# A change to a kernel

A Trainium2 kernel in raw Bass for eight cores. Each change is traced through the code before it is run; then its result is given, and at the end why.

## The inputs

From the reference program:

~~~python
D_MODEL = 1024
BATCH = 4
SEQ = 8192
DEPTH = 1
ATTN_HEADS = 8
HEAD_DIM = 64
ATTN_QK_WIDTH = ATTN_HEADS * 2 * HEAD_DIM
ATTN_V_WIDTH = ATTN_HEADS * 2 * HEAD_DIM
ATTN_WIDTH = ATTN_V_WIDTH
CONV_WIDTH = D_MODEL
CONV_K = 3
N_BRANCHES = 2
NUM_BUCKETS = 32
MAX_DISTANCE = 128
Q_BLOCK = 128
DEEPNORM_ALPHA = (2.0 * DEPTH) ** 0.25
DEEPNORM_BETA = (8.0 * DEPTH) ** -0.25
LN_EPS = 1e-5
RMS_EPS = 1e-5
NEG_INF = -1e30
IN_WIDTHS = [ATTN_QK_WIDTH, ATTN_QK_WIDTH, ATTN_V_WIDTH, ATTN_WIDTH,
             CONV_WIDTH, CONV_WIDTH, CONV_WIDTH, CONV_WIDTH]
IN_SPLITS = [int(s) for s in np.cumsum(IN_WIDTHS)[:-1]]
IN_TOTAL = int(sum(IN_WIDTHS))
kernel_name = "hybrid_diffattn_shortconv_gated_merge"
def setup_inputs(seed: int = 0) -> dict:
    key = jax.random.key(seed)
    ks = jax.random.split(key, 24)
    f32 = jnp.float32
    d = D_MODEL
    x = jax.random.normal(ks[0], (BATCH, SEQ, d), f32)
    c = jax.random.normal(ks[1], (BATCH, d), f32)
    w_ada = jax.random.normal(ks[2], (DEPTH, d, 3 * d), f32) * (d ** -0.5) * 0.1
    b_ada = jax.random.normal(ks[3], (DEPTH, 3 * d), f32) * 0.02
    col_scale = [1.0, 1.0, DEEPNORM_BETA, 1.0, 1.0, 1.0, DEEPNORM_BETA, 1.0]
    pieces = [jax.random.normal(kk, (DEPTH, d, wdt), f32) * (d ** -0.5) * sc
              for kk, wdt, sc in zip(jax.random.split(ks[4], len(IN_WIDTHS)), IN_WIDTHS, col_scale)]
    w_in = jnp.concatenate(pieces, axis=-1)
    lambda_q1 = jax.random.normal(ks[5], (DEPTH, HEAD_DIM), f32) * 0.1
    lambda_k1 = jax.random.normal(ks[6], (DEPTH, HEAD_DIM), f32) * 0.1
    lambda_q2 = jax.random.normal(ks[7], (DEPTH, HEAD_DIM), f32) * 0.1
    lambda_k2 = jax.random.normal(ks[8], (DEPTH, HEAD_DIM), f32) * 0.1
    subln_gain = 1.0 + 0.02 * jax.random.normal(ks[9], (DEPTH, 2 * HEAD_DIM), f32)
    rel_bias = jax.random.normal(ks[10], (NUM_BUCKETS, ATTN_HEADS), f32) * 0.3
    conv_w = jax.random.normal(ks[11], (DEPTH, CONV_K, CONV_WIDTH), f32) * (CONV_K ** -0.5)
    w_branch = jax.random.normal(ks[12], (DEPTH, N_BRANCHES, ATTN_WIDTH, d), f32) * (ATTN_WIDTH ** -0.5) * DEEPNORM_BETA
    w_gate = jax.random.normal(ks[13], (DEPTH, d, N_BRANCHES * d), f32) * (d ** -0.5)
    b_gate = jax.random.normal(ks[14], (DEPTH, N_BRANCHES * d), f32) * 0.1
    w_out = jax.random.normal(ks[15], (DEPTH, d, d), f32) * (d ** -0.5) * DEEPNORM_BETA
    ln_gain = 1.0 + 0.02 * jax.random.normal(ks[16], (DEPTH, d), f32)
    ln_bias = 0.02 * jax.random.normal(ks[17], (DEPTH, d), f32)
    return {"x": x, "c": c, "w_ada": w_ada, "b_ada": b_ada, "w_in": w_in,
            "lambda_q1": lambda_q1, "lambda_k1": lambda_k1, "lambda_q2": lambda_q2, "lambda_k2": lambda_k2,
            "subln_gain": subln_gain, "rel_bias": rel_bias, "conv_w": conv_w, "w_branch": w_branch,
            "w_gate": w_gate, "b_gate": b_gate, "w_out": w_out, "ln_gain": ln_gain, "ln_bias": ln_bias}
~~~

## The kernel

This version passes the check below. Parts that the changes do not touch are left out, as marked.

~~~python
import math
from contextlib import ExitStack
import numpy as np
import concourse.bass as bass
import concourse.mybir as mybir
from concourse.bass_utils import run_bass_kernel_spmd
F32 = mybir.dt.float32
BF16 = mybir.dt.bfloat16
ALU = mybir.AluOpType
AF = mybir.ActivationFunctionType
AX = mybir.AxisListType
D = 1024
S = 8192
NCORES = 8
LN_EPS = 1e-5
RMS_EPS = 1e-5
LAMBDA_INIT = 0.8 - 0.6 * math.exp(0.0)
ALPHA = 2.0 ** 0.25
NF = 512
class _Op:
    __slots__ = ("eng", "fn", "dma", "deps", "need", "sem", "val", "prev", "idx")
class Sched:
    NP = 12
# ... lines 24 to 40 left out
    def family(k):
        return (k if isinstance(k, str) else k[0]).rstrip("0123456789")
    def add(self, eng, fn, reads=(), writes=(), dma=False):
        op = _Op()
        op.eng, op.fn, op.dma = eng, fn, dma
        op.need, op.sem, op.val, op.prev = False, None, None, 0
        op.idx = self.n
        self.n += 1
        cand = []
        wset = set(writes)
        for k in reads:
            if k in wset:
                continue
            w = self.lastw.get(k)
            if w is not None:
                cand.append(w)
        for k in wset:
            w = self.lastw.get(k)
            if w is not None:
                cand.append(w)
            cand.extend(self.readers.get(k, ()))
        for k in list(reads) + list(wset):
            if k in self.touched:
                continue
            self.touched.add(k)
            f = self.family(k)
            self.fam.setdefault(f, []).append(k)
            for g in self.alias.get(f, ()):
                for k2 in self.fam.get(g, ()):
                    w = self.lastw.get(k2)
                    if w is not None:
                        cand.append(w)
                    cand.extend(self.readers.get(k2, ()))
        latest = {}
        deps = []
        seen = set()
        for d in cand:
            if id(d) in seen:
                continue
            seen.add(id(d))
            if d.dma:
                deps.append(d)
                continue
            if d.eng == "pe" and eng == "pe" and not dma:
                continue
            cur = latest.get(d.eng)
            if cur is None or d.idx > cur.idx:
                latest[d.eng] = d
        for d in latest.values():
            d.need = True
            deps.append(d)
        op.deps = deps
        for k in wset:
            self.lastw[k] = op
            self.readers[k] = []
        for k in reads:
            if k not in wset:
                self.readers.setdefault(k, []).append(op)
        self.ops.append(op)
        return op
    def dma(self, eng, out, in_, reads=(), writes=()):
        return self.add(eng, lambda e: e.dma_start(out=out, in_=in_), reads, writes, dma=True)
    def _pool(self, q):
        if q not in self.dpool:
            self.dpool[q] = [self.es.enter_context(self.nc.semaphore(f"d_{q}_{i}")) for i in range(self.NP)]
            self.dval[q] = [0] * self.NP
            self.dcnt[q] = 0
        return self.dpool[q]
    def run(self):
        nc = self.nc
        ops, self.ops = self.ops, []
        for op in ops:
            if op.dma:
# ... lines 114 to 116 left out
                slot = i % self.NP
                op.sem = pool[slot]
                op.prev = self.dval[op.eng][slot]
                self.dval[op.eng][slot] += 16
                op.val = self.dval[op.eng][slot]
            elif op.need:
                if op.eng not in self.sem:
                    self.sem[op.eng] = self.es.enter_context(nc.semaphore(f"s_{op.eng}"))
# ... lines 125 to 132 left out
        def mk(e):
            def body(eng):
                waited = sched.waited.setdefault(e, {})
                for op in by.get(e, ()):
                    w = {}
                    for d in op.deps:
# ... lines 139 to 141 left out
                        if k not in w or w[k][1] < d.val:
                            w[k] = (d.sem, d.val)
                    if op.dma and op.prev > 0:
                        k = id(op.sem)
                        if k not in w or w[k][1] < op.prev:
# ... lines 147 to 156 left out
                if e in sched.dpool:
                    for slot, sem in enumerate(sched.dpool[e]):
                        v = sched.dval[e][slot]
                        k = id(sem)
                        if v > 0 and waited.get(k, 0) < v:
                            eng.wait_ge(sem, v)
                            waited[k] = v
            return body
        with nc.Block() as block:
            block.tensor(mk("pe"))
            block.scalar(mk("act"))
            block.vector(mk("dve"))
            block.gpsimd(mk("pool"))
            block.sync(mk("sp"))
class Mem:
    def __init__(self, nc, sc):
        self.nc, self.sc = nc, sc
        self.cur = 0
        self.dead = []
    class Scope:
        def __init__(self, mem):
            self.mem = mem
        def __enter__(self):
            self.es = ExitStack()
            self.base = self.mem.cur
            self.live = []
            return self
        def __exit__(self, *a):
            self.mem.dead += self.live
            self.mem.cur = self.base
            self.es.close()
        def __call__(self, name, shape, dt=F32):
            m = self.mem
            n = 4 if dt == F32 else 2
            for d in shape[1:]:
                n *= d
# ... lines 193 to 196 left out
            for g, a, b in m.dead:
                if a < hi and lo < b:
                    m.sc.alias.setdefault(f, set()).add(g)
            self.live.append((f, lo, hi))
            return self.es.enter_context(m.nc.sbuf_tensor(name, list(shape), dt))
    def scope(self):
        return Mem.Scope(self)
def MM(out, lhsT, rhs, start=True, stop=True):
    return lambda e: e.matmul(out, lhsT, rhs, start=start, stop=stop)
def TR(out, in_, idn):
    return lambda e: e.transpose(out, in_, idn)
def ACTV(out, in_, func, bias=None, scale=None):
    kw = {}
    if bias is not None:
        kw["bias"] = bias
    if scale is not None:
        kw["scale"] = scale
    return lambda e: e.activation(out, in_, func, **kw)
def TT(out, in0, in1, op):
    return lambda e: e.tensor_tensor(out, in0, in1, op)
def TS(out, in0, s1, s2, op0, op1=None):
    if op1 is None:
        return lambda e: e.tensor_scalar(out, in0, s1, None, op0)
    return lambda e: e.tensor_scalar(out, in0, s1, s2, op0, op1)
def STT(out, in0, scalar, in1, op0, op1):
    return lambda e: e.scalar_tensor_tensor(out, in0, scalar, in1, op0, op1)
def CP(out, in_):
    return lambda e: e.tensor_copy(out, in_)
def MSET(out, v):
    return lambda e: e.memset(out, v)
def build_nc():
    nc = bass.Bass("TRN2", target_bir_lowering=False)
    def din(name, shape, dt=F32):
        return nc.dram_tensor(name, list(shape), dt, kind="ExternalInput").ap()
# ... lines 231 to 253 left out
    out = nc.dram_tensor("out", [4096, D], F32, kind="ExternalOutput").ap()
    skind = "Internal"
    kT_scr = nc.dram_tensor("kT_scr", [8, 128, S], BF16, kind=skind).ap()
    v_scr = nc.dram_tensor("v_scr", [8, 128, 64, 130], BF16, kind=skind).ap()
    qT_scr = nc.dram_tensor("qT_scr", [8, 128, 4096], BF16, kind=skind).ap()
    uT_scr = nc.dram_tensor("uT_scr", [8, 128, 8, 512], BF16, kind=skind).ap()
    o_scr = nc.dram_tensor("o_scr", [4096, D], BF16, kind=skind).ap()
    ya_scr = nc.dram_tensor("ya_scr", [8, 128, 8, 512], BF16, kind=skind).ap()
    yc_scr = nc.dram_tensor("yc_scr", [8, 128, 8, 512], BF16, kind=skind).ap()
    fp_scr_t = nc.dram_tensor("fp_scr", [8, NF], F32, kind=skind)
    fp_scr = fp_scr_t.ap()
    with ExitStack() as es:
        sc = Sched(nc, es)
        mem = Mem(nc, sc)
        PS = [es.enter_context(nc.psum_tensor(f"ps{i}", [128, 1024], F32)) for i in range(4)]
        PSB = [p.bitcast(BF16) for p in PS]
        def bk(i, h=None):
            if h is None:
                return [("ps", i, 0), ("ps", i, 1)]
            return [("ps", i, h)]
        def pv(b, n=512):
            return PS[b[0]][:, b[1] * 512: b[1] * 512 + n]
        psrot = [4]
        def next_bank():
            i = psrot[0] % 8
            psrot[0] += 1
            return (i // 2, i % 2)
        ev = [0]
        def evac(out_ap, in_ap, reads, writes, scale=None, bias=None):
            ev[0] += 1
            if ev[0] % 2 == 0:
                if scale is None:
                    sc.add("dve", CP(out_ap, in_ap), reads=reads, writes=writes)
                elif bias is None:
                    sc.add("dve", TS(out_ap, in_ap, scale, None, ALU.mult), reads=reads, writes=writes)
                else:
                    sc.add("dve", TS(out_ap, in_ap, scale, bias, ALU.mult, ALU.add), reads=reads, writes=writes)
            else:
                if scale is None:
                    sc.add("act", ACTV(out_ap, in_ap, AF.Copy), reads=reads, writes=writes)
                elif bias is None:
                    sc.add("act", ACTV(out_ap, in_ap, AF.Copy, scale=scale), reads=reads, writes=writes)
                else:
                    sc.add("act", ACTV(out_ap, in_ap, AF.Identity, bias=bias, scale=scale), reads=reads, writes=writes)
        def bn(out_ap, in_ap, reads, writes):
            sc.add("dve", lambda e: e.bn_stats(out_ap, in_ap), reads=reads, writes=writes)
        def bna(out_ap, in_ap, reads, writes):
            sc.add("dve", lambda e: e.bn_aggr(out_ap, in_ap), reads=reads, writes=writes)
        def wsrc(w, c0, n=256):
            return w[:, c0:c0 + n].rearrange("(k p) c -> p k c", p=128)
        sp_ = es.enter_context(mem.scope())
        ident_f = sp_("ident_f", [128, 128])
        ident = sp_("ident", [128, 128], BF16)
        mhalf = sp_("mhalf", [128, 16])
        modc = sp_("modc", [128, 16])
        scale1 = sp_("scale1", [128, 8])
        G1 = sp_("G1", [128, D])
        neglam = sp_("neglam", [128, 1])
        gain08 = sp_("gain08", [128, 128])
        uTh = sp_("uTh", [128, 8, 128], BF16)
        hmask = sp_("hmask", [128, 128])
        TPb = sp_("TPb", [128, 8, 4, 64], BF16)
        convw = sp_("convw", [128, 8, 3])
        bgate = sp_("bgate", [128, 16])
        ccol = sp_("ccol", [128, 8])
        QORD = [0, 11, 1, 10, 2, 9, 3, 15, 4, 14, 5, 13, 6, 12, 7, 8]
        UORD = [x_ for y_ in range(8) for x_ in (15 - y_, y_)]
        with mem.scope() as sba:
            wq = sba("wq", [128, 8, 1024], BF16)
            wk = sba("wk", [128, 8, 1024], BF16)
            wv = sba("wv", [128, 8, 1024], BF16)
            uT = [sba(f"uT{i}", [128, 8, 512], BF16) for i in range(2)]
            uo = [sba(f"uo{i}", [128, 8, 512], BF16) for i in range(2)]
            ksb = [sba("ksb0", [128, 8, 512], BF16)]
            xt = [sba(f"xt{i}", [128, 4, D]) for i in range(2)]
            stg = [sba(f"stgA{i}", [128, 8, 256]) for i in range(2)]
            xn = [sba(f"xn{i}", [128, 4, D], BF16) for i in range(2)]
            ksb.append(sba("ksb1", [128, 8, 512], BF16))
            stats = [sba(f"stats{i}", [128, 4, 12]) for i in range(2)]
            mv = [sba(f"mv{i}", [128, 4, 2]) for i in range(2)]
            rstd = [sba(f"rstd{i}", [128, 4]) for i in range(2)]
            sth = sba("sth", [128, 12])
            mvh = sba("mvh", [128, 2])
            rsh = sba("rsh", [128, 1])
            with mem.scope() as sb0:
                crep = sb0("crep", [128, 8, 128])
                prod = sb0("prod", [128, 8, 128])
                bac = sb0("bac", [128, 24])
                lv = sb0("lv", [128, 4, 64])
                lt = sb0("lt", [128, 2, 64])
                ls = sb0("ls", [128, 2])
                le = sb0("le", [128, 2])
                gcol = sb0("gcol", [128, 128])
                rba = sb0("rba", [33, 8])
                aug = sb0("aug", [33, NF])
                nrb = sb0("nrb", [8, 1])
                fps = sb0("fps", [8, NF])
                TPf = sb0("TPf", [128, 8, 2, 64])
                def ld_x(t):
                    s = t % 2
                    sc.dma("sp", xt[s][:], x_kv[t * 512:(t + 1) * 512, :].rearrange("(a p) d -> p a d", p=128),
                           writes=[("xt", s)])
                ring = [uo[0], uo[1], ksb[0], ksb[1]]
                ringk = [[("uo", 0, 0), ("uo", 0, 1)], [("uo", 1, 0), ("uo", 1, 1)],
                         [("ksb", 0, m) for m in range(8)], [("ksb", 1, m) for m in range(8)]]
                ringf = [r.bitcast(F32)[:].rearrange("p k c -> p (k c)") for r in ring]
                def ld_ada(k):
                    sc.dma("sp", ringf[k % 4], w_ada[k * 128:(k + 1) * 128, 0:2048], writes=ringk[k % 4])
                ctr = [0]
                wq_a = ([(wk, "wk", 1024, c0) for c0 in range(0, 1024, 256)]
                        + [(wv, "wv", 2048, c0) for c0 in range(0, 1024, 256)]
                        + [(wq, "wq", 0, c0) for c0 in range(0, 1024, 256)])
                def pump_wa(n):
                    for _ in range(n):
                        if wq_a:
                            dst_, key_, base_, c0_ = wq_a.pop(0)
                            s_ = ctr[0] % 2
                            ctr[0] += 1
                            sc.dma("sp", stg[s_][:], wsrc(w_in, base_ + c0_), writes=[("stgA", s_)])
                            if s_ == 0:
                                sc.add("act", ACTV(dst_[:, :, c0_:c0_ + 256], stg[s_][:], AF.Copy), reads=[("stgA", s_)],
                                       writes=[(key_, c0_ // 256)])
                            else:
                                sc.add("dve", CP(dst_[:, :, c0_:c0_ + 256], stg[s_][:]), reads=[("stgA", s_)],
                                       writes=[(key_, c0_ // 256)])
                sc.dma("sp", crep[:], c_rep, writes=["crep"])
                ld_x(0)
                for k in range(4):
                    ld_ada(k)
                sc.dma("act", ident_f[:], ident_in, writes=["ident_f"])
                sc.dma("act", bac[:], b_ada_col, writes=["bac"])
                sc.dma("act", rba[0:32, :], rel_bias, writes=["rba0"])
                sc.dma("act", nrb[:], rb31, writes=["nrb"])
                sc.dma("act", aug[:], a_aug, writes=["aug"])
                sc.dma("act", lv[:], lamv, writes=["lv"])
                sc.dma("act", gcol[:], gain_rep, writes=["gcol"])
                sc.dma("act", ccol[:], c_col, writes=["ccol"])
                sc.dma("act", hmask[:], halo_mask, writes=["hmask"])
                sc.dma("act", convw[:], conv_col, writes=["convw"])
                sc.dma("act", bgate[:], b_gate_col, writes=["bgate"])
                sc.add("dve", CP(ident[:], ident_f[:]), reads=["ident_f"], writes=["ident"])
                sc.add("dve", MSET(mhalf[:], -0.5), writes=["mhalf"])
                sc.add("dve", MSET(rba[32:33, :], -30000.0), writes=["rba1"])
                sc.add("dve", TS(gain08[:], gcol[:], 1.0 - LAMBDA_INIT, None, ALU.mult), reads=["gcol"], writes=["gain08"])
                sc.add("dve", TS(nrb[:], nrb[:], -1.0, None, ALU.mult), writes=["nrb"])
# ... lines 399 to 401 left out
                sc.add("dve", lambda e: e.reduce_sum(ls[:, 1:2], lt[:, 1, :], AX.X), reads=["lt1"], writes=["ls1"])
                sc.add("act", ACTV(le[:], ls[:], AF.Exp), reads=["ls0", "ls1"], writes=["le"])
                sc.add("dve", STT(neglam[:], le[:, 1:2], -LAMBDA_INIT, le[:, 0:1], ALU.add, ALU.subtract),
                       reads=["le"], writes=["neglam"])
                sc.add("pe", MM(PS[2][0:8, 0:NF], rba[:, :], aug[:, :]), reads=["rba0", "rba1", "aug"], writes=bk(2, 0))
                sc.add("act", ACTV(fps[:], PS[2][0:8, 0:NF], AF.Exp, bias=nrb[:, 0:1]), reads=["nrb"],
                       writes=bk(2, 0) + ["fps"])
                sc.dma("act", fp_scr, fps[:], reads=["fps"], writes=["fp_scr"])
                for hf in range(2):
                    for dl in range(2):
                        sc.dma("act", TPf[64 * hf:64 * hf + 64, :, dl, :],
                               bass.AP(fp_scr_t, hf * 256 + 128 * (1 - dl), [[1, 64], [NF, 8], [1, 64]]),
                               reads=["fp_scr"], writes=[("TPf", hf, dl)])
                def ln_stats(s):
                    for a in range(4):
                        for hh in range(2):
                            bn(stats[s][:, a, hh * 6:(hh + 1) * 6], xt[s][:, a, hh * 512:(hh + 1) * 512],
                               [("xt", s)], [("stats", s, a, hh)])
                        bna(mv[s][:, a, :], stats[s][:, a, :], [("stats", s, a, 0), ("stats", s, a, 1)], [("mv", s, a)])
                    sc.add("dve", TS(rstd[s][:], mv[s][:, :, 1], LN_EPS, None, ALU.add),
                           reads=[("mv", s, a) for a in range(4)], writes=[("rstd", s)])
                    sc.add("pool", TT(rstd[s][:], rstd[s][:], mhalf[:, 0:4], ALU.pow), reads=["mhalf"],
                           writes=[("rstd", s)])
                    for a in range(4):
                        sc.add("dve", TS(xn[s][:, a, :], xt[s][:, a, :], mv[s][:, a, 0:1], rstd[s][:, a:a + 1],
                                         ALU.subtract, ALU.mult),
                               reads=[("xt", s), ("mv", s, a), ("rstd", s)], writes=[("xn", s, a)])
                ln_stats(0)
                for k in range(8):
                    for cb in range(4):
                        sc.add("pe", MM(PS[cb // 2][:, (cb % 2) * 512:(cb % 2 + 1) * 512], crep[:, k, :],
                                        ringf[k % 4][:, cb * 512:(cb + 1) * 512], start=(k == 0), stop=(k == 7)),
                               reads=ringk[k % 4] + ["crep"], writes=bk(cb // 2, cb % 2))
                    if k < 4:
                        ld_ada(k + 4)
                    if k in (0, 1):
                        pump_wa(1)
                for i in range(2):
                    sc.add("dve", TT(prod[:], PS[i][:].rearrange("p (b x) -> p b x", b=8),
                                     bass.AP(ident_f, 0, [[128, 128], [0, 8], [1, 128]]), ALU.mult),
                           reads=["ident_f"], writes=bk(i) + ["prod"])
                    sc.add("dve", (lambda o_, i_: lambda e: e.reduce_sum(o_, i_, AX.X))(modc[:, 8 * i:8 * i + 8], prod[:]),
                           reads=["prod"], writes=[("modc", i)])
                    sc.add("dve", TT(modc[:, 8 * i:8 * i + 8], modc[:, 8 * i:8 * i + 8], bac[:, 8 * i:8 * i + 8], ALU.add),
                           reads=["bac"], writes=[("modc", i)])
                sc.add("dve", TS(scale1[:], modc[:, 8:16], 1.0, None, ALU.add), reads=[("modc", 1)], writes=["scale1"])
                mk_ = [("modc", 0), "scale1"]
                pump_wa(2)
                ld_x(1)
                sc.add("dve", MSET(TPb[:, :, 0, :], 0.0), writes=["TPb0"])
                sc.add("dve", MSET(TPb[:, :, 3, :], 1.0), writes=["TPb3"])
            qsb = sba("qsb", [128, 8, 512], BF16)
            vsb = [sba(f"vsb{i}", [128, 4, 8, 130], BF16) for i in range(2)]
            def ln_uT(s):
                for dmc in range(8):
                    b = next_bank()
                    for a in range(4):
                        sc.add("pe", TR(PSB[b[0]][:, b[1] * 1024 + a * 128: b[1] * 1024 + (a + 1) * 128],
                                        xn[s][:, a, dmc * 128:(dmc + 1) * 128], ident[:]),
                               reads=[("xn", s, a), "ident"], writes=bk(*b))
                    evac(uT[s][:, dmc, :], PSB[b[0]][:, b[1] * 1024: b[1] * 1024 + 512],
                         reads=mk_, writes=bk(*b) + [("uT", s, dmc)],
                         scale=scale1[:, dmc:dmc + 1], bias=modc[:, dmc:dmc + 1])
            KT, VT, QT = [None, None], [None, None], [None, None]
            def load_piece(h, pc):
                hs = h % 2
                sc.dma("sp", QT[hs][:, pc * 1024:(pc + 1) * 1024], qT_scr[h][:, pc * 1024:(pc + 1) * 1024],
                       reads=[("qT_scr", 2 * pc), ("qT_scr", 2 * pc + 1)], writes=[("QT", hs, pc)])
                sc.dma("sp", KT[hs][:, pc * 2048:(pc + 1) * 2048], kT_scr[h][:, pc * 2048:(pc + 1) * 2048],
                       reads=[("kT_scr", t) for t in range(4 * pc, 4 * pc + 4)], writes=[("KT", hs, pc)])
                sc.dma("sp", VT[hs][:, pc * 16:(pc + 1) * 16, :], v_scr[h][:, pc * 16:(pc + 1) * 16, :],
                       reads=[("v_scr", t, a) for t in range(4 * pc, 4 * pc + 4) for a in range(4)],
                       writes=[("VT", hs, pc)])
            def a_tile(t):
                s = t % 2
                j = t // 2
                o = j % 2
                ln_uT(s)
                if t == 0:
                    sc.add("dve", CP(TPb[:, :, 1:3, :], TPf[:, :, :, ::-1]),
                           reads=[("TPf", hf, dl) for hf in range(2) for dl in range(2)], writes=["TPb"])
                    for i in range(2):
                        sc.add("pool", MSET(vsb[i][:, :, :, 128:130], 1.0), writes=[("vsb1", i)])
                if t + 1 < 16:
                    ln_stats((t + 1) % 2)
                if t + 2 < 16:
                    ld_x(t + 2)
                sc.add("pool", CP(uo[o][:, :, s * 256:(s + 1) * 256].rearrange("p k (b x) -> p k b x", b=4),
                                  uT[s][:].rearrange("p k (b x) -> p k b x", b=4)[:, :, :, 0:64]),
                       reads=[("uT", s, d) for d in range(8)], writes=[("uo", o, s)])
                for m in range(8):
                    pump_wa(1)
                    b = next_bank()
                    for k in range(8):
                        sc.add("pe", MM(pv(b), wk[:, k, m * 128:(m + 1) * 128], uT[s][:, k, :],
                                        start=(k == 0), stop=(k == 7)),
                               reads=[("uT", s, k), ("wk", m // 2)], writes=bk(*b))
                    evac(ksb[s][:, m, :], pv(b), reads=[], writes=bk(*b) + [("ksb", s, m)])
                sc.dma("sp", kT_scr[:, :, t * 512:(t + 1) * 512].rearrange("m p n -> p m n"), ksb[s][:],
                       reads=[("ksb", s, m) for m in range(8)], writes=[("kT_scr", t)])
                for a in range(4):
                    for cn in range(2):
                        b = next_bank()
                        for k in range(8):
                            sc.add("pe", MM(pv(b), uT[s][:, k, a * 128:(a + 1) * 128],
                                            wv[:, k, cn * 512:(cn + 1) * 512], start=(k == 0), stop=(k == 7)),
                                   reads=[("uT", s, k), ("wv", 2 * cn), ("wv", 2 * cn + 1)], writes=bk(*b))
                        evac(vsb[s][:, a, cn * 4:(cn + 1) * 4, 0:128], pv(b).rearrange("p (h d) -> p h d", h=4),
                             reads=[], writes=bk(*b) + [("vsb", s, a, cn)])
                    sc.dma("sp", v_scr[:, :, t * 4 + a, :].rearrange("h p d -> p h d"), vsb[s][:, a, :, :],
                           reads=[("vsb", s, a, cn) for cn in range(2)] + [("vsb1", s)], writes=[("v_scr", t, a)])
                if s == 1:
                    uok = [("uo", o, 0), ("uo", o, 1)]
                    sc.dma("sp", uT_scr[j], uo[o][:], reads=uok, writes=[("uT_scr", j)])
                    for m in range(8):
                        pump_wa(1)
                        b = next_bank()
                        for k in range(8):
                            sc.add("pe", MM(pv(b), wq[:, k, m * 128:(m + 1) * 128], uo[o][:, k, :],
                                            start=(k == 0), stop=(k == 7)),
                                   reads=uok + [("wq", m // 2)], writes=bk(*b))
                        evac(qsb[:, m, :], pv(b), reads=[], writes=bk(*b) + [("qsb", m)], scale=0.125)
                    sc.dma("sp", qT_scr[:, :, j * 512:(j + 1) * 512].rearrange("m p n -> p m n"), qsb[:],
                           reads=[("qsb", m) for m in range(8)], writes=[("qT_scr", j)])
            a_tile(0)
            a_tile(1)
            with mem.scope() as sbg:
                gw = [sbg(f"gw{i}", [128, D]) for i in range(2)]
                for k in range(8):
                    i = k % 2
                    sc.dma("sp", gw[i][:], w_ada[k * 128:(k + 1) * 128, 2048:3072], writes=[("gw", i)])
                    a_tile(2 + k)
                    if k == 0:
                        sc.add("dve", TS(G1[:], gw[i][:], ccol[:, k:k + 1], None, ALU.mult),
                               reads=[("gw", i), "ccol"], writes=["G1"])
                    else:
                        sc.add("dve", STT(G1[:], gw[i][:], ccol[:, k:k + 1], G1[:], ALU.mult, ALU.add),
                               reads=[("gw", i), "ccol"], writes=["G1"])
                ones_f = gw[0][:, 0:128]
                sc.add("dve", MSET(ones_f, 1.0), writes=[("gw", 0)])
                sc.dma("sp", gw[1][:], b_ada_g, writes=[("gw", 1)])
                a_tile(10)
                gb = [next_bank() for _ in range(2)]
                for hf in range(2):
                    sc.add("pe", MM(pv(gb[hf]), ones_f, G1[:, hf * 512:(hf + 1) * 512]), reads=["G1", ("gw", 0)],
                           writes=bk(*gb[hf]))
                for hf in range(2):
                    cs = slice(hf * 512, (hf + 1) * 512)
                    sc.add("dve", STT(G1[:, cs], pv(gb[hf]), 1.0, gw[1][:, cs], ALU.add, ALU.add), reads=[("gw", 1)],
                           writes=bk(*gb[hf]) + ["G1"])
            with mem.scope() as sbh:
                xh = sbh("xh", [128, D])
                xhn = sbh("xhn", [128, D], BF16)
                sc.dma("sp", xh[:], x_halo, writes=["xh"])
                a_tile(11)
                for hh in range(2):
                    bn(sth[:, hh * 6:(hh + 1) * 6], xh[:, hh * 512:(hh + 1) * 512], ["xh"], [("sth", hh)])
                bna(mvh[:], sth[:], [("sth", 0), ("sth", 1)], ["mvh"])
                sc.add("dve", TS(rsh[:], mvh[:, 1:2], LN_EPS, None, ALU.add), reads=["mvh"], writes=["rsh"])
                sc.add("pool", TT(rsh[:], rsh[:], mhalf[:, 0:1], ALU.pow), reads=["mhalf"], writes=["rsh"])
                a_tile(12)
                sc.add("dve", TS(xhn[:], xh[:], mvh[:, 0:1], rsh[:, 0:1], ALU.subtract, ALU.mult),
                       reads=["xh", "mvh", "rsh"], writes=["xhn"])
                a_tile(13)
                for dmc in range(8):
                    b = next_bank()
                    sc.add("pe", TR(PSB[b[0]][:, b[1] * 1024: b[1] * 1024 + 128], xhn[:, dmc * 128:(dmc + 1) * 128],
                                    ident[:]),
                           reads=["xhn", "ident"], writes=bk(*b))
                    evac(uTh[:, dmc, :], PSB[b[0]][:, b[1] * 1024: b[1] * 1024 + 128], reads=mk_,
                         writes=bk(*b) + [("uTh", dmc)], scale=scale1[:, dmc:dmc + 1], bias=modc[:, dmc:dmc + 1])
                a_tile(14)
            a_last = a_tile
        s1 = es.enter_context(mem.scope())
        wX = s1("wX", [128, 32768], BF16)
        wXv = wX[:].rearrange("p (k c) -> p k c", k=8)
        uTc = [s1(f"uTc{i}", [128, 8, 512], BF16) for i in range(2)]
        stgW = s1("stgW", [128, 8, 256])
        with mem.scope() as sbb:
            KT[0] = sbb("KT0", [128, S], BF16)
            VT[0] = sbb("VT0", [128, 64, 130], BF16)
            QT[0] = sbb("QT0", [128, 4096], BF16)
            NPB = 7
            PB = [sbb(f"PB{i}", [128, 2, 2, 256], BF16) for i in range(NPB)]
            for fam_, old_ in (("KT", ("xt",)), ("VT", ("xt", "stgA")), ("QT", ("stgA",))):
                assert sc.alias[fam_] == set(old_), (fam_, sc.alias[fam_])
            for pc in range(3):
                load_piece(0, pc)
            a_last(15)
            load_piece(0, 3)
            QT[1] = sbb("QT1", [128, 4096], BF16)
            KT[1] = sbb("KT1", [128, S], BF16)
            VT[1] = sbb("VT1", [128, 64, 130], BF16)
            NE = 4
            RL = [sbb(f"RL{i}", [128, 2, 2]) for i in range(NE)]
            NR = [sbb(f"NR{i}", [128, 2]) for i in range(NE)]
            T2 = [sbb(f"TX{i}", [128, 2, 128]) for i in range(NE)]
            XO = [sbb(f"XO{i}", [128, 2, 128]) for i in range(NE)]
            BS = [sbb(f"BS{i}", [128, 2, 6]) for i in range(NE)]
            MV = [sbb(f"MV{i}", [128, 2, 2]) for i in range(NE)]
            MQ = [sbb(f"MQ{i}", [128, 2]) for i in range(NE)]
            ON = [sbb(f"ON{i}", [128, 2, 128], BF16) for i in range(NE)]
            LAG = 2
            units = []
            post = {}
            strip = 0
            for h in range(8):
                for jj in (QORD if h == 0 else UORD):
                    for u in range(2 * jj + 2):
                        units.append((h, jj, u, strip))
                    last = len(units) - 1
                    for n_, nm in ((2, "x"), (3, "b"), (4, "o")):
                        post.setdefault(last + LAG + n_ - 1, []).append((nm, h, jj, strip))
                    strip += 1
            NU = len(units)
            def stage1(n):
                h, jj, u, st = units[n]
                s = n % 2
                hs = h % 2
                c0 = 128 if u == 2 * jj + 1 else 0
                qs = slice(jj * 256 + c0, (jj + 1) * 256)
                for a in range(2):
                    kb = 2 * u + a
                    for m in range(2):
                        rows = slice(64 * m, 64 * m + 64)
                        sc.add("pe", MM(PS[s][:, m * 512 + a * 256 + c0:m * 512 + a * 256 + 256],
                                        KT[hs][rows, kb * 128:(kb + 1) * 128], QT[hs][rows, qs]),
                               reads=[("KT", hs, kb // 16), ("QT", hs, jj // 4)], writes=bk(s, m))
            def stage2(n):
                h, jj, u, st = units[n]
                s = n % 2
                if jj == 14 and u == 4 and h + 1 < 8:
                    for pc in range(4):
                        load_piece(h + 1, pc)
                p = n % NPB
                pk = [("PB", p)]
                c0 = 128 if u == 2 * jj + 1 else 0
                src = PS[s][:].rearrange("p (m a x) -> p m a x", m=2, a=2)
                dst = PB[p][:].rearrange("p a m x -> p m a x")
                sc.add("act", ACTV(dst[:, :, :, c0:256], src[:, :, :, c0:256], AF.Exp), reads=[], writes=bk(s) + pk)
                tk = ["TPb", "TPb0", "TPb3"]
                if u == 2 * jj - 1:
                    tab = bass.AP(TPb, h * 256 + 128, [[2048, 128], [0, 2], [1, 64]])
                    o_ = PB[p][:, 1, :, 0:64]
                    sc.add("dve", TT(o_, o_, tab, ALU.mult), reads=tk, writes=pk)
                elif u >= 2 * jj:
                    w = 192 if u == 2 * jj else 128
                    tab = bass.AP(TPb, h * 256 + 64, [[2048, 128], [-64, 2], [0, 2], [1, w]])
                    o_ = PB[p][:, :, :, c0:c0 + w]
                    sc.add("dve", TT(o_, o_, tab, ALU.mult), reads=tk, writes=pk)
            def pvmm(n):
                h, jj, u, st = units[n]
                hs, p, e = h % 2, n % NPB, 2 + st % 2
                for c in range(2):
                    if c == 0 and u == 2 * jj + 1:
                        continue
                    for m in range(2):
                        for a in range(2):
                            kb = 2 * u + a
                            sc.add("pe", MM(PS[e][:, c * 512 + m * 129:c * 512 + m * 129 + 129],
                                            PB[p][:, a, m, c * 128:(c + 1) * 128], VT[hs][:, kb, 0:129],
                                            start=(kb == 0 and m == 0), stop=(m == 1 and kb == 4 * jj + 1 + 2 * c)),
                                   reads=[("PB", p), ("VT", hs, kb // 16)], writes=bk(e, c))
            def finish(nm, h, jj, st):
                e = st % NE
                pe_ = 2 + st % 2
                acc = [[PS[pe_][:, c * 512 + m * 129:c * 512 + m * 129 + 129] for m in range(2)] for c in range(2)]
                if nm == "x":
                    dens = bass.AP(PS[pe_], 128, [[1024, 128], [512, 2], [129, 2]])
                    sc.add("dve", (lambda o_, i_: lambda en: en.reciprocal(o_, i_))(RL[e][:], dens),
                           reads=[], writes=bk(pe_) + [("RL", e)])
                    sc.add("dve", TS(NR[e][:], RL[e][:, :, 1], neglam[:, 0:1], None, ALU.mult),
                           reads=[("RL", e), "neglam"], writes=[("NR", e)])
# ... lines 675 to 680 left out
                elif nm == "b":
# ... lines 682 to 686 left out
                    sc.add("dve", STT(MQ[e][:], MQ[e][:], RMS_EPS, MV[e][:, :, 1], ALU.add, ALU.add),
                           reads=[("MV", e, 0), ("MV", e, 1)], writes=[("MQ", e)])
                    sc.add("pool", TT(MQ[e][:], MQ[e][:], mhalf[:, 0:2], ALU.pow), reads=["mhalf"], writes=[("MQ", e)])
                elif nm == "o":
                    for c in range(2):
                        sc.add("dve", STT(ON[e][:, c, :], XO[e][:, c, :], MQ[e][:, c:c + 1], gain08[:], ALU.mult, ALU.mult),
                               reads=[("XO", e, c), ("MQ", e), "gain08"], writes=[("ON", e, c)])
                    sc.dma("sp", o_scr[jj * 256:(jj + 1) * 256, h * 128:(h + 1) * 128].rearrange("(c p) d -> p c d", c=2),
                           ON[e][:], reads=[("ON", e, 0), ("ON", e, 1)], writes=[("o_scr", jj // 2, h, jj % 2)])
            xq = list(range(16))
            def x_cast(i):
                sc.add("dve", CP(wXv[:, :, i * 256:(i + 1) * 256], stgW[:]), reads=["stgW"], writes=[("wX", i)])
            def x_load(i):
                sc.dma("sp", stgW[:], wsrc(w_in, 4096 + i * 256), writes=["stgW"])
            def ld_u(j):
                sc.dma("sp", uTc[j % 2][:], uT_scr[j], reads=[("uT_scr", j)], writes=[("uTc", j % 2)])
            stage1(0)
            stage1(1)
            for n in range(NU + LAG + 12):
# ... lines 706 to 711 left out
                for f_ in post.get(n, []):
                    finish(*f_)
                if n >= 200 and (n - 200) % 100 == 0 and (n - 200) // 100 <= 16:
                    i = (n - 200) // 100
                    if i > 0:
# ... lines 717 to 726 left out
        def mm8(b, w3, wkey, rhs_list, rkeys, n=512):
            for k in range(8):
                sc.add("pe", MM(pv(b, n), w3(k), rhs_list[k], start=(k == 0), stop=(k == 7)),
                       reads=rkeys + [wkey], writes=bk(*b))
        def wxc(c0):
            return (lambda k: wXv[:, k, c0:c0 + 128]), ("wX", c0 // 256)
        y_blocks = [(wza[:, :, i * 256:(i + 1) * 256], ("wza", i), w_in, 3072 + i * 256) for i in range(4)]
        srcs = [(w_gate, 0), (w_gate, 1024), (w_branch[0], 0), (w_branch[1], 0)]
# ... lines 735 to 737 left out
        def ld_o(j):
            sc.dma("sp", oT[:], o_scr[j * 512:(j + 1) * 512, :].rearrange("(a p) c -> p a c", p=128),
                   reads=[("o_scr", j, h, o) for h in range(8) for o in range(2)], writes=["oT"])
        with mem.scope() as sx:
# ... lines 742 to 750 left out
            def halo(cb):
                b1 = next_bank()
                mm8(b1, *wxc(1024 + cb * 128), hl, hk, n=128)
                b2 = next_bank()
                mm8(b2, *wxc(2048 + cb * 128), hl, hk, n=128)
                sc.add("dve", TT(vh[:, cb, :], pv(b1, 128), hmask[:], ALU.mult), reads=["hmask"],
                       writes=bk(*b1) + [("vh", cb)])
                sc.add("dve", TT(vh[:, cb, :], pv(b2, 128), vh[:, cb, :], ALU.mult), reads=[],
                       writes=bk(*b2) + [("vh", cb)])
            tc_ = 0
            for j in range(8):
# ... lines 762 to 764 left out
                for cb in range(8):
                    i = tc_ % 2
                    if tc_ % 4 == 2:
# ... lines 768 to 771 left out
                        if q < len(y_blocks):
                            _, _, w_, c_ = y_blocks[q]
                            sc.dma("sp", stgW[:], wsrc(w_, c_), writes=["stgW"])
                    tc_ += 1
                    if j == 0:
# ... lines 777 to 784 left out
                    mm8(bZ, *wxc(3072 + cb * 128), ul, ukeys)
                    sc.add("act", ACTV(Csb[i][:], pv(bC), AF.Copy), reads=[], writes=bk(*bC) + [("Csb", i)])
                    sc.add("act", ACTV(sz[i][:], pv(bZ), AF.Silu), reads=[], writes=bk(*bZ) + [("sz", i)])
                    t3 = tt[i][:].rearrange("p (c x) -> p c x", c=8)
                    sc.add("dve", TT(vv[i][:, :, 2:66], pv(bX).rearrange("p (c x) -> p c x", c=8),
                                     Csb[i][:].rearrange("p (c x) -> p c x", c=8), ALU.mult), reads=[("Csb", i)],
                           writes=bk(*bX) + [("vv", i)])
                    sc.add("pool", CP(vv[i][:, :, 0:2], vh[:, cb, 16 * j:16 * j + 16].rearrange("p (c x) -> p c x", c=8)),
                           reads=[("vh", cb)], writes=[("vv1", i)])
                    rk = [("vv", i), ("vv1", i), "convw"]
# ... lines 795 to 800 left out
                    sc.add("dve", TT(t2[i][:], pv(bB), tt[i][:], ALU.mult), reads=[("tt", i)],
                           writes=bk(*bB) + [("tz", i)])
                    sc.add("pool", TT(yc[s][:, cb, :], t2[i][:], sz[i][:], ALU.mult), reads=[("tz", i), ("sz", i)],
                           writes=[("ycx", s, cb)])
                sc.dma("sp", yc_scr[j], yc[s][:], reads=[("ycx", s, cb) for cb in range(8)], writes=[("yc_scr", j)])
                ld_u((j + 2) % 8)
                if j == 6:
# ... lines 808 to 820 left out
        with mem.scope() as sy:
# ... lines 822 to 840 left out
            def z_load():
                if nld[0] < len(z_blocks):
                    q = nld[0]
                    nld[0] += 1
                    sc.dma("sp", stgs[q % 3], wsrc(z_blocks[q][2], z_blocks[q][3]), writes=[stgk[q % 3]])
            def z_cast():
                if ncs[0] < len(z_blocks):
# ... lines 848 to 858 left out
            def ld_c(j):
                sc.dma("sp", yc[:], yc_scr[j], reads=[("yc_scr", j)], writes=["ycy"])
# ... lines 861 to 947 left out
def _bucket(n):
    if n < 16:
        return n
    v = np.log(np.float32(n) / np.float32(16.0)) / np.float32(math.log(128 / 16)) * np.float32(16.0)
    return min(16 + int(np.float32(v)), 31)
# ... lines 953 to 991 left out
    for core in range(NCORES):
# ... lines 993 to 1014 left out
def out_rows(core):
    return np.arange(S).reshape(64, 2, 64)[:, core % 2].reshape(-1)
_NC_CACHE = {}
def kernel(**inputs):
    if "nc" not in _NC_CACHE:
        _NC_CACHE["nc"] = build_nc()
    nc = _NC_CACHE["nc"]
    maps = make_in_maps(inputs)
    res = run_bass_kernel_spmd(nc, maps, core_ids=list(range(NCORES)))
    outp = np.empty((4, S, D), np.float32)
    for core in range(NCORES):
        b, half = core // 2, core % 2
        o = np.asarray(res.results[core]["out"]).reshape(64, 64, D)
        outp[b].reshape(64, 2, 64, D)[:, half] = o
    return outp
~~~

## The check

Each version is built for the chip and then run in the instruction-level simulator with its race detector on. The run must end, and the outputs must be finite and agree with the reference within bounds. A version can fail by a data race, a semaphore race, a deadlock, NaN or inf, wrong values, a read of memory that it has not written, or a refusal by the build. The simulator fills memory that was never written with NaN and refuses most reads of bytes that still belong to an earlier tile.

## Change 1, to the kernel above

~~~diff
--- before.py
+++ after.py
@@ -316,7 +316,7 @@
         convw = sp_("convw", [128, 8, 3])
         bgate = sp_("bgate", [128, 16])
         ccol = sp_("ccol", [128, 8])
-        QORD = [0, 11, 1, 10, 2, 9, 3, 15, 4, 14, 5, 13, 6, 12, 7, 8]
+        QORD = [0, 11, 1, 10, 15, 2, 14, 3, 13, 9, 12, 8, 4, 7, 5, 6]
         UORD = [x_ for y_ in range(8) for x_ in (15 - y_, y_)]
         with mem.scope() as sba:
             wq = sba("wq", [128, 8, 1024], BF16)
@@ -462,11 +462,15 @@
                     evac(uT[s][:, dmc, :], PSB[b[0]][:, b[1] * 1024: b[1] * 1024 + 512],
                          reads=mk_, writes=bk(*b) + [("uT", s, dmc)],
                          scale=scale1[:, dmc:dmc + 1], bias=modc[:, dmc:dmc + 1])
-            KT, VT, QT = [None, None], [None, None], [None, None]
+            KT, VT, QZ = [None, None], [None, None], [None]
+            def load_q(h, pc):
+                for m in range(2):
+                    rows = slice(64 * m, 64 * m + 64)
+                    sc.dma("sp", QZ[0][rows, 4 * pc:4 * pc + 4, m, :],
+                           qT_scr[h][rows, pc * 1024:(pc + 1) * 1024].rearrange("p (j x) -> p j x", j=4),
+                           reads=[("qT_scr", 2 * pc), ("qT_scr", 2 * pc + 1)], writes=[("QZ", pc, m)])
             def load_piece(h, pc):
                 hs = h % 2
-                sc.dma("sp", QT[hs][:, pc * 1024:(pc + 1) * 1024], qT_scr[h][:, pc * 1024:(pc + 1) * 1024],
-                       reads=[("qT_scr", 2 * pc), ("qT_scr", 2 * pc + 1)], writes=[("QT", hs, pc)])
                 sc.dma("sp", KT[hs][:, pc * 2048:(pc + 1) * 2048], kT_scr[h][:, pc * 2048:(pc + 1) * 2048],
                        reads=[("kT_scr", t) for t in range(4 * pc, 4 * pc + 4)], writes=[("KT", hs, pc)])
                 sc.dma("sp", VT[hs][:, pc * 16:(pc + 1) * 16, :], v_scr[h][:, pc * 16:(pc + 1) * 16, :],
@@ -580,16 +584,19 @@
         with mem.scope() as sbb:
             KT[0] = sbb("KT0", [128, S], BF16)
             VT[0] = sbb("VT0", [128, 64, 130], BF16)
-            QT[0] = sbb("QT0", [128, 4096], BF16)
+            QZ[0] = sbb("QZ", [128, 16, 2, 256], BF16)
             NPB = 7
             PB = [sbb(f"PB{i}", [128, 2, 2, 256], BF16) for i in range(NPB)]
-            for fam_, old_ in (("KT", ("xt",)), ("VT", ("xt", "stgA")), ("QT", ("stgA",))):
+            for fam_, old_ in (("KT", ("xt",)), ("VT", ("xt", "stgA")), ("QZ", ("stgA", "xn"))):
                 assert sc.alias[fam_] == set(old_), (fam_, sc.alias[fam_])
+            for m in range(2):
+                sc.add("pool", MSET(QZ[0][64 * m:64 * m + 64, :, 1 - m, :], 0.0), writes=[("QZ9", m)])
             for pc in range(3):
+                load_q(0, pc)
                 load_piece(0, pc)
             a_last(15)
+            load_q(0, 3)
             load_piece(0, 3)
-            QT[1] = sbb("QT1", [128, 4096], BF16)
             KT[1] = sbb("KT1", [128, S], BF16)
             VT[1] = sbb("VT1", [128, 64, 130], BF16)
             NE = 4
@@ -619,26 +626,34 @@
                 s = n % 2
                 hs = h % 2
                 c0 = 128 if u == 2 * jj + 1 else 0
-                qs = slice(jj * 256 + c0, (jj + 1) * 256)
                 for a in range(2):
                     kb = 2 * u + a
-                    for m in range(2):
-                        rows = slice(64 * m, 64 * m + 64)
-                        sc.add("pe", MM(PS[s][:, m * 512 + a * 256 + c0:m * 512 + a * 256 + 256],
-                                        KT[hs][rows, kb * 128:(kb + 1) * 128], QT[hs][rows, qs]),
-                               reads=[("KT", hs, kb // 16), ("QT", hs, jj // 4)], writes=bk(s, m))
+                    sc.add("pe", MM(PS[s][:, a * 512:(a + 1) * 512].rearrange("p (m x) -> p m x", m=2)[:, :, c0:256],
+                                    KT[hs][:, kb * 128:(kb + 1) * 128], QZ[0][:, jj, :, c0:256]),
+                           reads=[("KT", hs, kb // 16), ("QZ", jj // 4, 0), ("QZ", jj // 4, 1), ("QZ9", 0), ("QZ9", 1)],
+                           writes=bk(s, a))
             def stage2(n):
                 h, jj, u, st = units[n]
                 s = n % 2
                 if jj == 14 and u == 4 and h + 1 < 8:
                     for pc in range(4):
                         load_piece(h + 1, pc)
+                if h + 1 < 8 and (jj, u) == ((8, 2) if h == 0 else (10, 2)):
+                    load_q(h + 1, 3)
+                    load_q(h + 1, 0)
+                if h > 0 and jj == 15 and u == 6:
+                    load_q(h, 2)
+                    load_q(h, 1)
                 p = n % NPB
                 pk = [("PB", p)]
                 c0 = 128 if u == 2 * jj + 1 else 0
-                src = PS[s][:].rearrange("p (m a x) -> p m a x", m=2, a=2)
-                dst = PB[p][:].rearrange("p a m x -> p m a x")
-                sc.add("act", ACTV(dst[:, :, :, c0:256], src[:, :, :, c0:256], AF.Exp), reads=[], writes=bk(s) + pk)
+                src = PS[s][:].rearrange("p (a m x) -> p a m x", m=2, a=2)
+                if c0 == 0:
+                    sc.add("act", ACTV(PB[p][:].rearrange("p a m x -> p (a m x)"), PS[s][:], AF.Exp), reads=[],
+                           writes=bk(s) + pk)
+                else:
+                    sc.add("act", ACTV(PB[p][:, :, :, c0:256], src[:, :, :, c0:256], AF.Exp), reads=[],
+                           writes=bk(s) + pk)
                 tk = ["TPb", "TPb0", "TPb3"]
                 if u == 2 * jj - 1:
                     tab = bass.AP(TPb, h * 256 + 128, [[2048, 128], [0, 2], [1, 64]])
~~~

### Trace

1. Hunks in order.
- `QORD` (head 0's strip order) becomes 0,11,1,10,15,2,14,3,13,9,12,8,4,7,5,6.
- `QT` is replaced by one buffer `QZ`. New `load_q(h, pc)`: two DMAs, keys `("QZ", pc, m)`. `load_piece` loses its Q load.
- `QZ[0]` is `[128,16,2,256]` bf16 in place of `QT0`. The alias assert changes. Two pool memsets, keys `("QZ9", m)`. `load_q(0, ·)` is added and `QT1` removed.
- `stage1`: one 128-row matmul per `a` into bank `bk(s, a)`, with 3-D output and moving operand.
- `stage2`: `load_q` triggers at (8,2)/(10,2) and (15,6); PSUM layout `(a m x)`; flat Exp when `c0 == 0`.

2. Space. Old: `QT0` + `QT1` = 2 × 8192 B. New: 16·2·256·2 = 16384 B. The scope total is unchanged. The `PB` tiles start 8192 B later and `KT1` starts where it did.

3. Does the alias assert hold? The offset lines of `__call__` are left out; sizes are taken unpadded, relative to the common base of `sba` and `s1`.
- `sba`: wq, wk, wv 0–49152; uT 49152–65536; uo 65536–81920; ksb0 81920–90112; xt0 90112–106496; xt1 106496–122880; stgA0 122880–131072; stgA1 131072–139264; xn0 139264–147456; xn1 147456–155648; ksb1 155648–163840.
- `s1`: wX 0–65536; uTc to 81920; stgW to 90112.
- `sbb`: KT0 90112–106496 (xt only); VT0 is 64·130·2 = 16640 B, 106496–123136 (xt, stgA). Both agree with the kept assert entries.
- QZ 123136–139520 overlaps stgA and xn0 over 139264–139520. That set is `("stgA", "xn")`, so the assert is satisfied.

4. The 256 shared bytes. In xn0 they are `xn[0][:, 0, 0:128]`. In QZ they are offsets 16128–16384: jj = 15 starts at 15360, m = 1 at 15872, so x = 128..255. Rows 0:64 are written by the memset with m = 0 (`QZ[0][0:64, :, 1, :]`), rows 64:128 by `load_q(·, 3)` with m = 1. Does `a_last(15)`, added after the memsets, touch xn0? For t = 15, s = 1: `ln_uT(1)` reads xn1, and `if t + 1 < 16` skips `ln_stats`. xn0 was last written by `ln_stats(0)` in `a_tile(13)` and last read by the transposes of `a_tile(14)`. `pump_wa` finds `wq_a` empty: 12 entries, 4 used early and 8 in `a_tile(0)`, so stgA is idle too.

5. Are the memsets ordered after those old accesses? The key is `("QZ9", m)`. `family` returns `k[0].rstrip("0123456789")` = `"QZ"`. On first touch `add` walks `self.alias["QZ"]` and collects last writers and readers of every stgA and xn key. The memsets therefore wait on the PE transposes of `a_tile(14)`, the DVE writes of xn and the stgA DMAs and casts. Each `("QZ", pc, m)` key gets the same walk at its first touch. For pc = 3, touched after `a_last(15)`, this includes the xn1 readers as well.

6. PB moved: PB0..6 now span 139520–153856 (2048 B each), over xn0 and xn1; before, 131328–145664. xn1 is read by `a_last(15)`. The alias set for family `PB` is computed at allocation from `m.dead`, and `("PB", p)` is first touched in `stage2`, after `a_last(15)` was added. The Exp into PB4 (147712 onward) thus depends on those transposes through the alias walk.

7. Memset against `load_q`. The memset writes rows 64m.., slot `1 - m`; the DMA writes the same rows, slot `m`. The bytes are disjoint, and together they cover all of QZ. The two memsets write different partitions and read nothing, so the Q7-core ordering warning in the Trainium skill's "GPSIMD Engine Reference" has no read to apply to. Start partitions are 0 and 64, in SBUF. `stage1` lists both `QZ9` keys as reads.

8. `load_q` shapes: destination `[64, 4, 256]`, source columns `pc*1024..` split `(j x)`, j = 4, so strip jj = 4pc + j gets columns jj·256.., as the old `qs`. Reads `qT_scr` 2pc and 2pc+1. pc = 2 needs j = 4, 5 (tiles 9, 11, done). pc = 3 needs j = 7, written in `a_last(15)`, and `load_q(0, 3)` follows it.

9. Matmul values. `out[key, m, x] = Σ_p KT[p, key]·QZ[p, jj, m, x]`. For m = 0 rows 64:128 are zero, for m = 1 rows 0:64. KT is finite and fully loaded, so the result equals the old 64-row products. Output is 512 fp32 (c0 = 0) or 2×128 at offsets 128 and 384, within bank `a`. By the skill's "PSUM — Partial Sum Buffer", one output fits one bank and `start=True` overwrites the addressed columns. Each bank has a single matmul per unit. The Exp reads `(a m x)` into PB's `[a, m, x]`; for c0 = 128 it reads only written columns. It still declares `bk(s)`, both banks.

10. Single-buffer timing, head h > 0, order 15,0,14,1,13,2,12,3,11,4,10,5,9,6,8,7. Piece 3 (jj 12–15) ends at strip 12, piece 0 at strip 3; both precede strip 10. At (10, 2), `load_q(h+1, 3)` and `(h+1, 0)` overwrite only finished pieces, with a write-after-read dependency on PE via `self.readers`. Pieces 2 and 1 serve strips 11,4,10,5,9,6,8,7 and are reloaded at (15, 6) of the next head. The lines calling `stage1` in the main loop are left out; the printed prologue shows two units of lead and `PS[n % 2]` bounds it. At u = 6 of strip 15 (32 units), all of strip 7 of the prior head has been added. First use of the new piece 2 is strip 11, eight strips later.

11. Head 0. The new `QORD` holds all 16 values once. Pieces 0 and 3 (0,1,15,2,14,3,13,12) all come before strip 8, at position 12. After (8, 2) remain 8,4,7,5,6, pieces 2 and 1 only, still head 0's. Head 1 starts at strip 15 (piece 3 loaded), then 0. Head 7: the `h + 1 < 8` guard skips the first trigger and `h > 0` loads its pieces 2 and 1. Each trigger unit exists: u ranges to 2jj+1.

12. Shorter strips and `post`. `finish` steps fall at last+3, +4, +5; the accumulator bank is `2 + st % 2`. A hazard needs strip st+2's `pvmm` to start before strip st's "x". The shortest gap is strip 0 (2 units) in the middle of two others, as in `UORD` 15,0,14; in `QORD` strip 0 is first, and middles are 11, 1 (4 units) or longer. The new order has gaps of at least 4 units, above that minimum; the lines placing `pvmm` are left out.

13. Removed waits: the `QT` keys vanish with their only readers. The `load_piece(h+1)` trigger at (14, 4) writes `KT[1-hs]`, `VT[1-hs]`, whose readers are tracked by key. All dependencies point to earlier-added operations, so no cycle forms; DMA semaphore slots wait on `op.prev`.

14. Weighing. No fault was found. The riskiest new access is the pool memset over the bytes shared with xn0, closed by `family` stripping `"QZ9"` to `"QZ"` and the alias walk in `add`; next is the reload at (8, 2)/(10, 2), closed by the orders in steps 10–11. Remaining doubt lies in the 3-D matmul output at build. The forecast is a pass.

Verdict before the run: it passes the check (chance of passing: 82 in 100).

### Result

The version failed with a data race.

~~~text
RaceCondition: Serialization hazard (Pool instruction with Q7 core 4 writing SBUF partitions 64-79 then Pool instruction with Q7 core 0 writing SBUF partitions 64-79): the earlier instruction is Pool instruction #38 and engine Pool is only synchronized with Pool instructions through #37 when the current instruction issues; two Q7 cores both reading, or both writing, the same 16 SBUF partitions at the same time can corrupt data and hang the Pool engine (seen on trn2 hardware). Make the Pool engine wait for the earlier instruction's completion before it issues the current one.
Earlier instruction:
I-49446 :  PL TensorCopy out=[dt.bfloat16@uo1_set:[[4096, 128], [512, 8], [1, 256]]] in=[dt.bfloat16@uT0_set:[[4096, 128], [128, 32], [1, 64]]] 
Current instruction:
I-49451 :  PL Memset out=[dt.bfloat16@QZ_set+524288:[[8192, 64], [512, 16], [1, 256]]] mode=Const constant=0  update:S[s_pool]++1
~~~

## Trying a fix

The message names the m = 1 memset: `QZ_set+524288` is row 64 of 8192 elements. Pool cores count from the operand's start partition, so core 0 serves partitions 64-79 there. In the `uo`/`uT` copy of `a_tile(14)`, Pool instruction #38, which starts at partition 0, core 4 serves them. The memset's alias walk covers `stgA` and `xn`, not `uo` or `uT`, so nothing makes it wait for that copy. Step 7 looked only for a read, but two writes suffice. The change set it off by issuing a half-height memset on Pool. The repair must keep differing core assignments from overlapping. A Pool wait before the memset would leave the copy of `a_last(15)` exposed behind it; issuing both memsets from `"dve"` closes both sides. No other printed Pool operand starts above partition 0.

~~~diff
--- before.py
+++ after.py
@@ -591,5 +591,5 @@
                 assert sc.alias[fam_] == set(old_), (fam_, sc.alias[fam_])
             for m in range(2):
-                sc.add("pool", MSET(QZ[0][64 * m:64 * m + 64, :, 1 - m, :], 0.0), writes=[("QZ9", m)])
+                sc.add("dve", MSET(QZ[0][64 * m:64 * m + 64, :, 1 - m, :], 0.0), writes=[("QZ9", m)])
             for pc in range(3):
                 load_q(0, pc)
~~~

The Vector engine has no Q7 cores, and `add` still gives the memsets their alias waits on `stgA` and `xn` and gives `stage1` its wait through `QZ9`. Those waits point to earlier operations, so no cycle forms; space is unchanged. A memset has no inputs, so differing start quadrants cannot meet. The remaining risk is a second fault behind the first, in the `load_q` reloads or the moved `PB` tiles, whose dependencies trace cleanly. A pass is likely. Chance of passing: 86 in 100.

The patched version passed the check.

The run confirms that nothing else in the change trips this check; the patched version was not run on a chip. The patch cures the fault: the memsets use no Q7 cores now. It gives up clearing on Pool and puts both memsets into the DVE queue before the work of `a_last(15)`. What matters is the start at partition 64, not the half height: the m = 0 memset starts at partition 0, keeps the usual core numbering and was moved along with the other. That a Pool wait alone would fall short was reasoned, not run.

## Why change 1 failed

The deciding rule comes from the message: two Q7 cores must not both read, or both write, the same 16 SBUF partitions at once, even at different bytes. The Trainium skill's "GPSIMD Engine Reference" says that consecutive Pool instructions are no barrier between cores. Before the change the printed Pool operands all started at partition 0, so each partition group kept one core. The message reports corruption and hangs seen on trn2; no chip run is shown here.

The trace in hindsight. Step 7 went wrong: "The two memsets write different partitions and read nothing, so the Q7-core ordering warning ... has no read to apply to." It compared the memsets with each other and with `load_q`, never with the Pool instruction before them. It noted "Start partitions are 0 and 64" without weighing it against the cores' numbering.

The printed code showed that the m = 1 memset is the only printed Pool instruction that starts off partition 0, and that none of its dependencies from step 5 reaches the `uo` copy. The rule that turns this into a fault is the message's.

Step 14 carried the mistake on. It called the Pool memset closed by the alias walk, which covers only the old bytes in `stgA` and `xn`, and it left the remaining doubt to the 3-D matmul output, which the patched version keeps and which passed.

To carry over. When a change adds or alters a GpSimd compute instruction, compare the start partition of its SBUF operands with those of the Pool instructions before and after it. Where different cores would both read, or both write, the same 16 partitions, check that the later instruction waits for the earlier one's completion, even where the bytes are disjoint.
